# A change to a kernel

A Trainium2 kernel in raw Bass for eight cores. Each change is traced through the code before it is run; then its result is given, and at the end why.

## The inputs

From the reference program:

~~~python
D_MODEL = 1024
BATCH = 8
SEQ = 2048
DEPTH = 1
DEC_BATCH = 128
DEC_SEQ = 1
PAST_LEN = 16384
PAGE_SIZE = 128
D_A = D_MODEL
G_A = 8
D_B = D_MODEL
G_B = 8
DG_B = D_B // G_B
CHUNK = 128
CONV_W = 3
D_FF = 2816
P_DIM = 256
N_IN = 3 * D_A + 2 * D_B + 2 * D_MODEL
EPS = 1e-6
kernel_name = "hybrid_shortconv_gmlp_convffn_step"
def setup_inputs(seed: int = 0) -> dict:
    key = jax.random.key(seed)
    ks = jax.random.split(key, 24)
    f32 = jnp.float32
    def nrm(k, shape, scale):
        return jax.random.normal(k, shape, f32) * scale
    def gain(k, shape):
        return 1.0 + 0.05 * jax.random.normal(k, shape, f32)
    return {
        "x_prompt": nrm(ks[0], (BATCH, SEQ, D_MODEL), 1.0),
        "x_sample": nrm(ks[1], (DEC_BATCH, DEC_SEQ, D_MODEL), 1.0),
        "p_prompt": nrm(ks[2], (DEPTH, BATCH, SEQ, P_DIM), 1.0),
        "p_sample": nrm(ks[3], (DEPTH, DEC_BATCH, DEC_SEQ, P_DIM), 1.0),
        "state_conv_a": nrm(ks[4], (DEPTH, DEC_BATCH, CONV_W - 1, D_A), 1.0),
        "state_conv_ffn": nrm(ks[5], (DEPTH, DEC_BATCH, CONV_W - 1, 2 * D_FF), 1.0),
        "g_mix": gain(ks[6], (DEPTH, D_MODEL)),
        "w_in": nrm(ks[7], (DEPTH, D_MODEL, N_IN), D_MODEL ** -0.5),
        "w_conv_a": nrm(ks[8], (DEPTH, CONV_W, D_A), CONV_W ** -0.5),
        "w_out_a": nrm(ks[9], (DEPTH, D_A, D_MODEL), D_A ** -0.5),
        "g_v": gain(ks[10], (DEPTH, D_B)),
        "w_spatial": nrm(ks[11], (DEPTH, G_B, CHUNK, CHUNK), CHUNK ** -0.5),
        "b_spatial": 1.0 + 0.05 * jax.random.normal(ks[12], (DEPTH, G_B, CHUNK), f32),
        "w_out_b": nrm(ks[13], (DEPTH, D_B, D_MODEL), D_B ** -0.5),
        "w_o": nrm(ks[14], (DEPTH, D_MODEL, D_MODEL), 0.5 * D_MODEL ** -0.5),
        "g_ffn": gain(ks[15], (DEPTH, D_MODEL)),
        "w_up": nrm(ks[16], (DEPTH, D_MODEL, 2 * D_FF), D_MODEL ** -0.5),
        "w_conv_ffn": nrm(ks[17], (DEPTH, CONV_W, 2 * D_FF), CONV_W ** -0.5),
        "w_down": nrm(ks[18], (DEPTH, D_FF, D_MODEL), 0.5 * D_FF ** -0.5),
        "g_ple": gain(ks[19], (DEPTH, D_MODEL)),
        "w_ple_gate": nrm(ks[20], (DEPTH, D_MODEL, D_MODEL), D_MODEL ** -0.5),
        "w_ple": nrm(ks[21], (DEPTH, P_DIM, D_MODEL), P_DIM ** -0.5),
        "g_final": gain(ks[22], (D_MODEL,)),
    }
~~~

## The kernel

This version passes the check below. Parts that the changes do not touch are left out, as marked.

~~~python
import contextlib
import itertools
import numpy as np
import concourse.bass as bass
import concourse.mybir as mybir
from concourse.bass_utils import run_bass_kernel_spmd
F32 = mybir.dt.float32
BF16 = mybir.dt.bfloat16
AF = mybir.ActivationFunctionType
ALU = mybir.AluOpType
D = 1024
SEQ = 2048
NS = 16
DFF = 2816
NIN = 7168
PD = 256
EPS = 1e-6
NCORES = 8
TT = 1040
WB = 1044
NCST = 128 + 56 + 132 + 8
def slab_items():
# ... lines 23 to 44 left out
ITEMS = slab_items()
ITEM_W = {"w256": 256, "w512": 512, "ple": 1024}
ITEM_OFF = list(itertools.accumulate([128 * nk * ITEM_W[kind] for kind, _, _, nk, _ in ITEMS], initial=0))
NWPK = ITEM_OFF[-1]
class Prog:
    ENGS = ("pe", "act", "dve", "pool", "sp")
    def __init__(self):
        self.ops = {e: [] for e in self.ENGS}
        self.ticket = {e: 0 for e in self.ENGS}
        self.pending = {e: False for e in self.ENGS}
        self.last_write = {}
        self.readers = {}
        self.known = {e: {} for e in self.ENGS}
        self.dma_count = {}
# ... lines 59 to 83 left out
    def _register(self, tok, reads, writes):
        for r in reads:
            d = self.readers.setdefault(r, {})
            if d.get(tok[0], 0) < tok[1]:
                d[tok[0]] = tok[1]
        for w in writes:
            self.last_write[w] = tok
            self.readers[w] = {}
    @staticmethod
    def _flat(seq):
        out = []
        for x in seq:
            if isinstance(x, list):
                out.extend(x)
            else:
                out.append(x)
        return out
    def op(self, eng, fn, reads=(), writes=(), signal=True):
        reads = self._flat(reads); writes = self._flat(writes)
        waits = self._deps(eng, reads, writes)
        if signal:
            self.ticket[eng] += 1
            tok = (eng, self.ticket[eng])
            self.pending[eng] = False
        else:
            tok = (eng, self.ticket[eng] + 1)
            self.pending[eng] = True
        self.ops[eng].append((fn, waits, ("eng", eng) if signal else None))
        self._register(tok, reads, writes)
        return tok
    def dma(self, eng, fn, sem, reads=(), writes=(), tok_override=None):
        reads = self._flat(reads); writes = self._flat(writes)
        waits = self._deps(eng, reads, writes)
        self.dma_count[sem] = self.dma_count.get(sem, 0) + 1
        tok = tok_override or (sem, 16 * self.dma_count[sem])
        self.ops[eng].append((fn, waits, ("dma", sem)))
        self._register(tok, reads, writes)
        return tok
    def final_wait(self, eng, toks):
        deps = {}
        for k, v in toks:
            deps[k] = max(deps.get(k, 0), v)
        self.ops[eng].append((None, list(deps.items()), None))
    def sem_names(self):
        names = set(self.ENGS)
        names.update(self.dma_count.keys())
        return sorted(names)
    def emit(self, block, sems):
        engmap = {"pe": block.tensor, "act": block.scalar, "dve": block.vector,
                  "pool": block.gpsimd, "sp": block.sync}
        for e in self.ENGS:
            ops = self.ops[e]
            if not ops:
                continue
            assert not self.pending[e], e
            def body(engine, ops=ops):
                for fn, waits, sig in ops:
                    for k, v in waits:
                        engine.wait_ge(sems[k], v)
                    if fn is None:
                        continue
                    ins = fn(engine)
                    if sig is not None:
                        if sig[0] == "eng":
                            ins.then_inc(sems[sig[1]], 1)
                        else:
                            ins.then_inc(sems[sig[1]], 16)
            engmap[e](body)
class Rot:
    def __init__(self, items):
        self.items = items
        self.i = 0
        self.held = set()
    def get(self, hold=False):
        while True:
            q = self.i % len(self.items)
            self.i += 1
            if q not in self.held:
                break
        if hold:
            self.held.add(q)
        return self.items[q]
    def free(self, res):
        self.held = {q for q in self.held if self.items[q][1] != res}
def bc_mid(ap, reps):
    p = [list(x) for x in ap.ap]
    return bass.AP(ap.tensor, ap.offset, [p[0], [0, reps], p[1]])
def bc_last(ap, reps):
    p = [list(x) for x in ap.ap]
    return bass.AP(ap.tensor, ap.offset, [p[0], p[1], [0, reps]])
def build_program():
    nc = bass.Bass("TRN2", target_bir_lowering=False)
    P = Prog()
    def din(name, shape):
        return nc.dram_tensor(name, list(shape), F32, kind="ExternalInput").ap()
    def dout(name, shape):
        return nc.dram_tensor(name, list(shape), F32, kind="ExternalOutput").ap()
# ... lines 181 to 192 left out
    with es:
        def sb(name, shape, dt):
            return es.enter_context(nc.sbuf_tensor("s_" + name, list(shape), dt))
        h = sb("h", [128, 8, D], F32)
        hs = sb("hs", [128, 8, NS], F32)
        xn = sb("xn", [128, 8, TT], BF16)
        R1 = sb("R1", [128, 9216 + 2 * 8 * TT], BF16)
        vn3 = R1[:, 0:9216].rearrange("p (t f) -> p t f", t=9)
        m3 = R1[:, 0:8 * TT].rearrange("p (k t) -> p k t", k=8)
# ... lines 202 to 206 left out
        xst = [R1f[:, top - D:top]] + [R1f[:, 4608 + (t - 1) * D:4608 + t * D] for t in range(1, 8)]
        pT = sb("pT", [128, 2, TT], BF16)
        ring = sb("ring", [128, 8, 2048], BF16)
        cst = sb("cst", [128, NCST], F32)
        idf = cst[:, 0:128]; cols1 = cst[:, 128:184]; wcfT = cst[:, 184:316]; w00 = cst[:, 316:324]
        idb = sb("idb", [128, 128], BF16)
        ones = sb("ones", [128, 128], BF16)
        WsT = sb("WsT", [128, 8, 128], BF16)
        Ds = sb("Ds", [16, 8, 16], BF16)
        bbcw = sb("bbcw", [128, 1024], F32)
        bbc = bbcw[:, :].rearrange("p (j t) -> p j t", j=8)
        gvbc = sb("gvbc", [128, 1024], F32)
        gfbc = sb("gfbc", [128, 1024], F32)
        carry_a = sb("carry_a", [128, 2, 8], F32)
        carry_f = sb("carry_f", [128, 2, 44], F32)
        corr = sb("corr", [128, 44, 2], F32)
        saT = sb("saT", [128, NS, 2, 8], F32)
        sfT = sb("sfT", [128, NS, 2, 44], F32)
        sacca = sb("sacca", [128, 8, NS], F32)
        saccf = sb("saccf", [128, 44, NS], F32)
        st_ss = sb("st_ss", [128, 96], F32)
        st_r = sb("st_r", [128, 96], F32)
        mhalf = sb("mhalf", [128, NS], F32)
        epsc = sb("epsc", [128, 1], F32)
        rsS = sb("rsS", [128, 2, NS], F32)
        xnbs = [sb(f"xnb{i}", [128, 1024], BF16) for i in range(6)]
        wides = [sb(f"wd{i}", [128, WB], F32) for i in range(8)]
        PS = es.enter_context(nc.psum_tensor("pq", [128, 4096], F32))
        wideR = Rot([(wides[i], [("wd", i, 0), ("wd", i, 1)]) for i in range(8)])
        xnbR = Rot([(xnbs[i], ("xnb", i)) for i in range(6)])
        class PsRot:
            def __init__(self):
                self.i = 0
                self.held = set()
            def get(self, n=1, hold=False):
                for d in range(16):
                    s = (self.i + d) % 8
                    if s + n <= 8 and not any(b in self.held for b in range(s, s + n)):
                        break
                else:
                    raise RuntimeError("no psum banks")
                self.i = (s + n) % 8
                if hold:
                    self.held.update(range(s, s + n))
                return PS[:, s * 512:(s + n) * 512], [("ps", b) for b in range(s, s + n)]
            def free(self, res):
                for r in res:
                    self.held.discard(r[1])
            def at(self, s, n=1):
                return PS[:, s * 512:(s + n) * 512], [("ps", b) for b in range(s, s + n)]
        psR = PsRot()
        tp_ctr = [0]
        def tp_bank():
            tp_ctr[0] += 1
            return psR.at(6 + tp_ctr[0] % 2)
        stat_ctr = [0]
        def stat():
            i = stat_ctr[0]
            stat_ctr[0] += 1
            assert i < 96
            return i
        def gcols(gi):
            return cols1[:, gi * 8:gi * 8 + 8]
        def wca(tap, j):
            return cols1[:, 32 + tap * 8 + j: 32 + tap * 8 + j + 1]
        def wcf(tap, c):
            return wcfT[:, tap * 44 + c: tap * 44 + c + 1]
        def MM(out, lhsT, rhs, start, stop, reads, writes, signal):
            P.op("pe", lambda e: e.matmul(out, lhsT=lhsT, rhs=rhs, start=start, stop=stop),
                 reads=reads, writes=writes, signal=signal)
        def TP(out, in_, ident, reads, writes, signal):
            P.op("pe", lambda e: e.transpose(out=out, in_=in_, identity=ident), reads=reads, writes=writes, signal=signal)
        def ACTV(out, in_, func, reads, writes, **kw):
            P.op("act", lambda e: e.activation(out=out, in_=in_, func=func, **kw), reads=reads, writes=writes)
        def ACP(out, in_, reads, writes):
            P.op("act", lambda e: e.copy(out=out, in_=in_), reads=reads, writes=writes)
        def TTT(eng, out, in0, in1, op, reads, writes):
            P.op(eng, lambda e: e.tensor_tensor(out=out, in0=in0, in1=in1, op=op), reads=reads, writes=writes)
        def STT(out, in0, scalar, in1, op0, op1, reads, writes):
            P.op("dve", lambda e: e.scalar_tensor_tensor(out=out, in0=in0, scalar=scalar, in1=in1, op0=op0, op1=op1),
                 reads=reads, writes=writes)
        def CPY(eng, out, in_, reads, writes):
            P.op(eng, lambda e: e.tensor_copy(out=out, in_=in_), reads=reads, writes=writes)
        outs_tok = []
        def store(dst, src, sem, src_res):
            outs_tok.append(P.dma("sp", (lambda e: e.dma_start(out=dst, in_=src)), sem, reads=[src_res]))
        def sem_of(res):
            return "st%d" % res[0][1]
        all_items = ITEMS + ITEMS
        NIT = len(all_items)
        class Ring:
            def __init__(self):
                self.next_load = 0
                self.limit = 1
                self.slot_ptr = 0
                self.occupant = [None] * 8
                self.released = set()
                self.item_slot = {}
            def _try_load(self):
# ... lines 306 to 310 left out
                s = self.slot_ptr
                if ns == 2 and s % 2 == 1:
                    s = (s + 1) % 8
                for q in range(ns):
                    occ = self.occupant[(s + q) % 8]
                    if occ is not None and occ not in self.released:
                        return False
                width = ITEM_W[kind]
                flat = ring[:, s:s + ns, :].rearrange("p a b -> p (a b)")
                land = flat[:, 0:nk * width]
                dst = land.rearrange("p (k n) -> p k n", k=nk)
                o = ITEM_OFF[i % len(ITEMS)]
                wsrc = wpk_d[o:o + 128 * nk * width].rearrange("(p l) -> p l", p=128)
                res = [("ring", (s + q) % 8) for q in range(ns)]
                P.dma("pool", (lambda e: e.dma_start(out=land, in_=wsrc)), f"wr{s}", writes=res)
                for q in range(ns):
                    self.occupant[(s + q) % 8] = i
# ... lines 328 to 331 left out
            def prefetch(self):
                while self._try_load():
                    pass
            def release(self, i):
                self.released.add(i)
                self.prefetch()
        R = Ring()
        item_ctr = [0]
        def next_item():
            i = item_ctr[0]
            item_ctr[0] += 1
            R.prefetch()
            assert i in R.item_slot, (i, R.next_load)
            dst, res = R.item_slot[i]
            return i, dst, res
        def load(dst, src, sem, writes, eng="sp", reads=()):
            P.dma(eng, (lambda e: e.dma_start(out=dst, in_=src)), sem, reads=reads, writes=writes)
        def load_h(pss, t, after=()):
            r0 = pss * 1024 + t * 128
            P.dma("sp", (lambda e: e.dma_start(out=h[:, t, :], in_=x_d[r0:r0 + 128, :])), f"xh{t}", reads=after, writes=[("h", t)])
        def load_xst(t):
            r0 = 1024 + t * 128
            P.dma("sp", (lambda e: e.dma_start(out=xst[t], in_=x_d[r0:r0 + 128, :])), f"xq{t}",
                  reads=["R1busy"], writes=[("xst", t)])
        load(cst[:, :], cst_d[:, :], "ldcst", ["cst"], eng="act")
        load_h(0, 0)
        load_h(0, 1)
        P.op("pool", lambda e: e.memset(mhalf[:], -0.5), writes=["mhalf"])
        P.op("pool", lambda e: e.memset(epsc[:], EPS), writes=["epsc"])
        R.prefetch()
        v0r = R.item_slot[0][1]
        for t, after in ((2, [("h", 0)]), (3, v0r), (4, [("h", 1)] + v0r), (5, [("h", 2)]), (6, [("h", 3)]), (7, [("h", 4)])):
            load_h(0, t, after)
        P.op("pool", lambda e: e.memset(ones[:], 1.0 / 1024.0), writes=["ones"])
        P.op("pool", lambda e: e.memset(carry_a[:], 0.0), writes=[("carry_a", j) for j in range(8)])
        ACTV(st_r[:, 95:96], mhalf[:, 0:1], AF.Gelu_apprx_tanh, ["mhalf"], [("rr", 95)])
        CPY("dve", idb[:], idf, ["cst"], ["idb"])
        P.op("dve", lambda e: e.tensor_scalar_mul(out=cols1[:, 8:32], in0=cols1[:, 8:32], scalar1=0.5), reads=["cst"], writes=["cst"])
        def setup_loads():
            rd = [("vn", 7)]
            load(gvbc[:], g_v.partition_broadcast(128), "ldgv", ["gvbc"], reads=rd)
            stg = [wideR.get(hold=True) for _ in range(2)]
            load(stg[0][0][:, 0:1024], w_spatial[:, :], "ldws", [stg[0][1]])
            load(stg[1][0][:, 0:128], tri_d[:, :], "ldtri", [stg[1][1]])
# ... lines 376 to 379 left out
            load(gfbc[:], g_final.partition_broadcast(128), "ldgf", ["gfbc"])
            P.op("dve", lambda e: e.tensor_scalar_mul(out=gfbc[:], in0=gfbc[:], scalar1=0.5), reads=["gfbc"], writes=["gfbc"])
            return stg
        def setup_spatial(stg):
            (ws, wsr), (tr, trr) = stg
            TTT("dve", WsT[:], ws[:, 0:1024].rearrange("p (j t) -> p j t", j=8), bc_mid(tr[:, 0:128], 8), ALU.mult, [wsr, trr], ["WsT"])
            for j in range(8):
                P.op("dve", lambda e, j=j: e.tensor_scalar_mul(out=Ds[:, j, :], in0=idf[0:16, 0:16], scalar1=w00[0:16, j:j + 1]),
                     reads=["cst"], writes=["Ds"])
            wideR.free(wsr)
            wideR.free(trr)
        def sumsq(src, reads, junk, junk_res, rows, scale=1.0 / 32.0):
            si = stat()
            ACTV(junk, src, AF.Square, reads, [junk_res, ("ss", si)], scale=scale, accum_out=st_ss[0:rows, si:si + 1])
            return si
        def rstd_col(si, rows):
            ss = st_ss[0:rows, si:si + 1]
            TTT("pool", ss, ss, epsc[0:rows, 0:1], ALU.add, [("ss", si), "epsc"], [("ss", si)])
            TTT("pool", st_r[0:rows, si:si + 1], ss, mhalf[0:rows, 0:1], ALU.pow, [("ss", si), "mhalf"], [("rr", si)])
        class TileNorm:
            def __init__(self, src, src_res, rows, col0, tile, gi, eng="dve", junk=None):
                self.src, self.src_res, self.rows, self.col0, self.tile, self.gi = src, src_res, rows, col0, tile, gi
                self.eng, self.junk = eng, junk
                self.xb = None
            def take(self):
                if self.xb is None:
                    self.xb, self.xbr = xnbR.get(hold=True)
            def sq(self):
                if self.junk is None:
                    self.take()
                    junk, jres = self.xb, self.xbr
                else:
                    junk, jres = self.junk
                self.si = sumsq(self.src, [self.src_res], junk[0:self.rows, 0:D], jres, self.rows, 1.0 / 64.0 if self.gi else 1.0 / 32.0)
                rstd_col(self.si, self.rows)
            def scale(self):
                self.take()
                out, r = self.xb[0:self.rows, :], st_r[0:self.rows, self.si:self.si + 1]
                rd = [self.src_res, ("rr", self.si)]
                if self.eng == "act":
                    ACTV(out, self.src, AF.Identity, rd, [self.xbr], scale=r)
                else:
                    P.op("dve", lambda e: e.tensor_scalar_mul(out=out, in0=self.src, scalar1=r), reads=rd, writes=[self.xbr])
            def tp(self, bank=None):
                pz, pzr = bank if bank is not None else tp_bank()
                pzb = pz.bitcast(BF16)
                r = self.rows
                for k in range(8):
                    TP(pzb[:, k * r:(k + 1) * r], self.xb[0:r, k * 128:(k + 1) * 128], idb[0:r, 0:r], [self.xbr, "idb"], pzr, k == 7)
                TTT("dve", xn[:, :, self.col0:self.col0 + r], pzb[:, 0:8 * r].rearrange("p (k t) -> p k t", k=8),
                    bc_last(gcols(self.gi), r), ALU.mult, pzr + ["cst"], [("xn", self.tile)])
                xnbR.free(self.xbr)
        class Pipe:
            def __init__(self):
                self.q = []
                self.unscaled = []
            def push(self, tn):
                tn.sq()
                self.scale()
                self.unscaled.append(tn)
                self.q.append(tn)
            def scale(self):
                while self.unscaled:
                    self.unscaled.pop(0).scale()
            def pop_tp(self, bank=None):
                self.q.pop(0).tp(bank)
        def xtiles(c0, n):
            return [("xn", t) for t in range(c0 // 128, (c0 + n - 1) // 128 + 1)]
        def proj(pt, ptr, wv, wres, u, src, src_res, c0, n):
            for k in range(8):
                MM(pt[:, 0:n], wv[:, k, u * 128:(u + 1) * 128], src[:, k, c0:c0 + n], k == 0, k == 7, wres + src_res, ptr, k == 7)
        def sample_sq(scale=0.5):
            sq, sqr = xnbR.get()
            sq3 = sq[:, 0:8 * NS].rearrange("p (k s) -> p k s", k=8)
            ACTV(sq3, hs[:, :, :], AF.Square, ["hs"], [sqr], scale=scale)
            return sq3, sqr
        def sample_norm(gi, out, sqp, bank):
            sq3, sqr = sqp
            pz, pzr = bank
            for k in range(8):
                MM(pz[:, 0:NS], ones[:], sq3[:, k, :], k == 0, k == 7, [sqr, "ones"], pzr, k == 7)
            P.op("dve", lambda e: e.tensor_scalar_add(out=rsS[:, 0, :], in0=pz[:, 0:NS], scalar1=EPS), reads=pzr, writes=["rsS0"])
            TTT("pool", rsS[:, 1, :], rsS[:, 0, :], mhalf[:, :], ALU.pow, ["rsS0", "mhalf"], ["rsS1"])
            wd, wdr = wideR.get(hold=True)
            t3 = wd[:, 0:8 * NS].rearrange("p (k s) -> p k s", k=8)
            def finish():
                TTT("dve", t3, hs[:, :, :], bc_mid(rsS[:, 1, :], 8), ALU.mult, ["hs", "rsS1"], [wdr])
                dst, dst_res = (t3, [wdr]) if out is None else out
                TTT("dve", dst, t3, bc_last(gcols(gi), NS), ALU.mult, [wdr, "cst"], dst_res)
                wideR.free(wdr)
                return wd, wdr
            return finish
        pipeA = Pipe()
        def A_push(pss, t):
            if pss == 0:
                pipeA.push(TileNorm(h[:, t, :], ("h", t), 128, t * 128, t, 0))
            else:
                pipeA.push(TileNorm(xst[t], ("xst", t), 128, t * 128, t, 0, "act"))
        vit = {}
        v_si = {}
        b_ctr = [0]
        def B_mm(pss, half, t):
            if half not in vit:
                vit[half] = next_item()
            _, wv, wres = vit[half]
            rows = NS if t == 8 else 128
            pz, pzr = psR.at(b_ctr[0] % 6)
            b_ctr[0] += 1
            for k in range(8):
                MM(pz[0:rows, :], xn[:, k, t * 128:t * 128 + rows], wv[:, k, :], k == 0, k == 7, wres + [("xn", t)], pzr, k == 7)
            ACTV(vn3[0:rows, t, half * 512:(half + 1) * 512], pz[0:rows, :], AF.Gelu_apprx_tanh, pzr, [("vn", t)])
            if half == 1:
                jk, jkr = xnbR.get()
                v_si[t] = sumsq(vn3[0:rows, t, :], [("vn", t)], jk[0:rows, :], jkr, rows)
                rstd_col(v_si[t], rows)
        def V_norm(pss, t):
            rows = NS if t == 8 else 128
            si = v_si[t]
            if pss == 1 and t >= 7:
                ob, obr = wideR.get()
                STT(ob[0:rows, 0:D], vn3[0:rows, t, :], st_r[0:rows, si:si + 1], gvbc[0:rows, :], ALU.mult, ALU.mult,
                    [("vn", t), ("rr", si), "gvbc"], [obr])
                store(cv_d[:, :] if t == 7 else cvs_d[:, :], ob[0:rows, 0:D], sem_of(obr), obr)
            STT(vn3[0:rows, t, :], vn3[0:rows, t, :], st_r[0:rows, si:si + 1], gvbc[0:rows, :], ALU.mult, ALU.mult,
                [("vn", t), ("rr", si), "gvbc"], [("vn", t)])
        heads = []
        for t in range(8):
            jk, jkr = wideR.get()
            heads.append(TileNorm(h[:, t, :], ("h", t), 128, t * 128, t, 0, junk=(jk[:, 0:512].bitcast(BF16), jkr)))
            heads[t].sq()
            if t == 5:
                R.limit = 2
                R.prefetch()
        R.limit = NIT
# ... lines 514 to 528 left out
        for half in range(2):
            R.release(vit.pop(half)[0])
        for pss in range(2):
            samp = pss == 1
            if samp:
                blocks = [(0, 347), (347, 347), (694, 346)]
            else:
                blocks = [(0, 512), (512, 512)]
            NB = len(blocks)
            ntile = 9 if samp else 8
            vjobs = [8] * (ntile - 8) + list(range(8))
            for jp in range(4):
# ... lines 541 to 543 left out
                for u in range(2):
                    j = jp * 2 + u
                    tx, txr = wideR.get(); cx, cxr = wideR.get()
                    if pss == 0:
                        P.op("pool", lambda e, cx=cx: e.memset(cx[:, 0:2], 0.0), writes=[cxr])
                    else:
                        CPY("pool", cx[:, 0:2], carry_a[:, :, j], [("carry_a", j)], [cxr])
                    for bi, (c0, n) in enumerate(blocks):
                        pX, pXr = psR.get()
                        proj(pX, pXr, wx, wxr, u, xn, xtiles(c0, n), c0, n)
                        ACP(tx[:, c0:c0 + n], pX[:, 0:n], pXr, [txr])
                    for bi, (c0, n) in enumerate(blocks):
                        pC, pCr = psR.get()
                        proj(pC, pCr, wc, wcr, u, xn, xtiles(c0, n), c0, n)
                        TTT("dve", cx[:, 2 + c0:2 + c0 + n], pC[:, 0:n], tx[:, c0:c0 + n], ALU.mult, pCr + [txr], [cxr])
                    CPY("pool", carry_a[:, :, j], cx[:, 1024:1026], [cxr], [("carry_a", j)])
                    ACTV(tx[:, 0:1024], cx[:, 0:1024], AF.Identity, [cxr, "cst"], [txr], scale=wca(0, j))
                    STT(tx[:, 0:1024], cx[:, 1:1025], wca(1, j), tx[:, 0:1024], ALU.mult, ALU.add, [cxr, txr, "cst"], [txr])
                    STT(tx[:, 0:1024], cx[:, 2:1026], wca(2, j), tx[:, 0:1024], ALU.mult, ALU.add, [cxr, txr, "cst"], [txr])
                    if samp:
                        STT(tx[:, 1024:1040], cx[:, 1026:1042], wca(2, j), sacca[:, j, :], ALU.mult, ALU.add,
                            [cxr, "sacca", "cst"], [txr])
                        CPY("pool", saT[:, :, 1, j], cx[:, 1026:1042], [cxr, "saT"], [("saTo", j)])
                    for bi, (c0, n) in enumerate(blocks):
                        pB, pBr = psR.get()
                        proj(pB, pBr, wb, wbr, u, xn, xtiles(c0, n), c0, n)
                        TTT("dve", ab[:, j, c0:c0 + n], pB[:, 0:n], tx[:, c0:c0 + n], ALU.mult, pBr + [txr], [("ab", j, bi)])
                    for _ in range(2 if j >= 1 else 0):
                        if vjobs:
                            V_norm(pss, vjobs.pop(0))
                    if pss == 0 and j == 4:
                        setup_spatial(stg)
                R.release(ix); R.release(ic); R.release(ib)
            for jp in range(4):
                iu, wu, wur = next_item()
                for u in range(2):
# ... lines 580 to 589 left out
                    TTT("dve", ts_[:, 0:1024].rearrange("p (a t) -> p a t", a=8), pS.rearrange("p (a t) -> p a t", a=8),
                        bc_mid(bbc[:, j, :], 8), ALU.add, pSr + ["bbc"], [tsr])
                    TTT("dve", us[:, j, 0:1024], ts_[:, 0:1024], tu[:, 0:1024], ALU.mult, [tsr, tur], [("us", j)])
                    if samp:
                        pq, pqr = psR.get()
                        MM(pq[:, 0:NS], vn3[0:NS, 8, j * 128:(j + 1) * 128], Ds[:, j, :], True, True, [("vn", 8), "Ds"], pqr, True)
                        STT(us[:, j, 1024:1040], pq[:, 0:NS], bbc[:, j, 0:1], tu[:, 1024:1040], ALU.add, ALU.mult,
                            pqr + [tur, "bbc"], [("us", j)])
                R.release(iu)
            if pss == 0:
                def wv(o, n):
                    return bc_last(o, n)
# ... lines 602 to 605 left out
                TTT("dve", t13, sv[1], wv(cols1[:, 40:48], NS), ALU.mult, ["saT", "cst"], [t1r])
                TTT("dve", sacca[:], sacca[:], t13, ALU.add, ["sacca", t1r], ["sacca"])
                fv = [sfT[:, :, r, :].rearrange("p s c -> p c s") for r in range(2)]
                t2, t2r = wideR.get()
                t23 = t2[:, 0:44 * NS].rearrange("p (c s) -> p c s", c=44)
                TTT("dve", saccf[:], fv[0], wv(wcfT[:, 0:44], NS), ALU.mult, ["sfT", "cst"], ["saccf"])
                TTT("dve", t23, fv[1], wv(wcfT[:, 44:88], NS), ALU.mult, ["sfT", "cst"], [t2r])
                TTT("dve", saccf[:], saccf[:], t23, ALU.add, ["saccf", t2r], ["saccf"])
                CPY("pool", saT[:, :, 0, :], saT[:, :, 1, :], ["saT", "sacca"], ["saT"])
                CPY("pool", sfT[:, :, 0, :], sfT[:, :, 1, :], ["sfT", "saccf"], ["sfT"])
            else:
                store(ca_d[:, :], carry_a[:].rearrange("p r j -> p (r j)"), "stca", [("carry_a", j) for j in range(8)])
                store(cas_d[:, :], saT[:].rearrange("p s r j -> p (s r j)"), "stcas", ["saT"] + [("saTo", j) for j in range(8)])
            P.dma("pool", (lambda e, pss=pss: e.dma_start(out=pT[:, :, 0:1024], in_=p_d[:, :, pss * 1024:(pss + 1) * 1024])),
                  "pl", writes=[("pT", 0)])
            if samp:
                P.dma("pool", (lambda e: e.dma_start(out=pT[:, :, 1024:1040], in_=ps_d[:, :, :])), "pls", writes=[("pT", 2)])
            for ip in range(4):
                iga, wga, wgar = next_item()
# ... lines 625 to 687 left out
            def up_mm(pp, ppr, wv_, wvr, u, q):
                proj(pp[:, q * 512:(q + 1) * 512], [ppr[q]], wv_, wvr, u, xn, xtiles(q * 512, 512), q * 512, 512)
            def up_conv(pp, ppr, cc):
                acc, accr = wideR.get()
                a = acc[:, 0:1024]
                ACTV(a, pp, AF.Identity, ppr + ["cst"], [accr], scale=wcf(2, cc))
                ACP(carry_f[:, :, cc], pp[:, 1022:1024], ppr + (["corr"] if pss == 1 else []), [("carry_f", cc)])
                STT(a[:, 1:1024], pp[:, 0:1023], wcf(1, cc), a[:, 1:1024], ALU.mult, ALU.add,
                    ppr + [accr, "cst", ("carry_f", cc)], [accr])
                STT(a[:, 2:1024], pp[:, 0:1022], wcf(0, cc), a[:, 2:1024], ALU.mult, ALU.add, ppr + [accr, "cst"], [accr])
                if pss == 1:
                    TTT("dve", a[:, 0:2], a[:, 0:2], corr[:, cc, :], ALU.add, [accr, "corr"], [accr])
                return a, accr
            def up_gate(c, fa, fb):
                def run():
                    ACTV(fa[0], fa[0], AF.Gelu_apprx_tanh, [fa[1]], [fa[1]])
                    TTT("pool", act[:, c, 0:1024], fa[0], fb[0], ALU.mult, [fa[1], fb[1]], [("act", c)])
                return run
            def up_sample(c, wa, war, wb, wbr, u):
                pz, pzr = psR.at(6)
                proj(pz, pzr, wa, war, u, xn, [("xn", 8)], 1024, NS)
                proj(pz[:, NS:2 * NS], pzr, wb, wbr, u, xn, [("xn", 8)], 1024, NS)
                o = sfT[:, 0, 1, c:c + 1]
                dst = bass.AP(o.tensor, o.offset, [[NS * 2 * 44, 128], [22, 2], [88, NS]])
                ACP(dst, pz[:, 0:2 * NS].rearrange("p (a s) -> p a s", a=2), pzr + ["sfT"], [("sfTo", c), ("sfTo", c + 22)])
            npair = 3 if samp else 4
            pair_ctr = [0]
            def new_pair():
                q = pair_ctr[0] % npair
                pair_ctr[0] += 1
                return psR.at(2 * q, 2)
            for cp in range(11):
                ia, wa, war = next_item()
                ib_, wb, wbr = next_item()
                pairs = {}
                if cp == 0 and samp:
                    order = [(0, "a", 0), "T6", (0, "b", 0), (1, "a", 0), "T7", "S0", "S1", (0, "a", 1), (0, "b", 1), "E0",
                             (1, "a", 1), (1, "b", 0), (1, "b", 1), "E1"]
# ... lines 726 to 728 left out
                else:
                    order = [(0, "a", 0), (0, "a", 1), (0, "b", 0), (0, "b", 1), "E0", (1, "a", 0), (1, "a", 1), (1, "b", 0), (1, "b", 1), "E1"]
                    if samp:
                        order[5:5] = ["S0"]
                        order.append("S1")
                for o in order:
                    if o == "T6":
                        pipe.pop_tp(psR.at(6 if samp else 7))
                    elif o == "T7":
                        pipe.pop_tp(psR.at(7 if samp else 5))
                    elif o in ("S0", "S1"):
                        u = int(o[1])
# ... lines 741 to 756 left out
            deferred.pop()()
            if samp:
                accs = []
                for half in range(2):
# ... lines 761 to 763 left out
                    TTT("dve", t3, up_v, bc_last(wcfT[:, 88 + half * 22:88 + half * 22 + 22], NS), ALU.mult,
                        [("sfTo", c) for c in range(half * 22, half * 22 + 22)] + ["cst"], [t1r])
                    TTT("dve", t3, t3, saccf[:, half * 22:(half + 1) * 22, :], ALU.add, [t1r, "saccf"], [t1r])
                    accs.append((t3, t1r))
                (a3, a3r), (b3, b3r) = accs
                ACTV(a3, a3, AF.Gelu_apprx_tanh, [a3r], [a3r])
                TTT("dve", act[:, :, 1024:1040], a3, b3, ALU.mult, [a3r, b3r], [("act", "s")])
            pipe = Pipe()
            if samp:
                store(cf_d[:, :], carry_f[:].rearrange("p r c -> p (r c)"), "stcf", [("carry_f", c) for c in range(44)])
                store(cfs_d[:, :], sfT[:].rearrange("p s r c -> p (s r c)"), "stcfs", ["sfT"] + [("sfTo", c) for c in range(44)])
            for half in range(2):
                its = [next_item() for _ in range(3)]
                hc = slice(half * 512, (half + 1) * 512)
                for grp in range(2):
                    bk = [psR.at(grp * 4 + q) for q in range(4)]
                    if samp and grp == 1:
                        pHs, pHsr = psR.at(2)
                    for q in range(3):
                        _, wv_, wvr = its[q]
                        lo, hi = q * 8, min(22, q * 8 + 8)
                        for tt in range(4):
# ... lines 786 to 790 left out
                            if q == 2:
                                STT(h[:, t, hc], pp, 2.0, h[:, t, hc], ALU.mult, ALU.add, ppr + [("h", t)], [("h", t)])
                                if half == 1:
                                    pipe.push(TileNorm(h[:, t, :], ("h", t), 128, t * 128, t, 2))
                        if samp and grp == 1:
                            for i in range(4):
                                for c in range(lo, hi):
                                    MM(pHs[:, i * NS:(i + 1) * NS], wv_[:, c - lo, i * 128:(i + 1) * 128], act[:, c, 1024:1040],
                                       i == 0 and c == 0, i == 3 and c == 21, wvr + [("act", "s")],
                                       pHsr + (["R1busy"] if c == 21 else []), c == hi - 1)
                            if q == 2:
                                hh = hsf[:, half * 64:(half + 1) * 64]
                                STT(hh, pHs[:, 0:64], 2.0, hh, ALU.mult, ALU.add, pHsr + ["hs"], ["hs"])
                        if pss == 0 and half == 0:
                            if (grp, q) == (0, 2):
                                sqp = sample_sq(1.0)
# ... lines 807 to 819 left out
                            R.release(its[q][0])
            pipe.scale()
            if pss == 0:
                for t in range(8):
                    load_xst(t)
            if samp:
                sqp = sample_sq()
            if pss == 0:
                R.limit = len(ITEMS) + 2
            wg = [next_item() for _ in range(2)]
            ipl, wpl, wplr = next_item()
            def y_sq(rec):
                t, tg, tgr = rec
                jk, jkr = xnbR.get()
                si = sumsq(tg[:, 0:D], [tgr], jk[:, :], jkr, 128, 1.0 / 64.0)
                rstd_col(si, 128)
                return (t, tg, tgr, si)
            def y_out(rec):
                t, tg, tgr, si = rec
                STT(tg[:, 0:D], tg[:, 0:D], st_r[:, si:si + 1], gfbc[:, :], ALU.mult, ALU.mult, [tgr, ("rr", si), "gfbc"], [tgr])
                store(y_d[pss * 1024 + t * 128:pss * 1024 + (t + 1) * 128, :], tg[:, 0:D], sem_of(tgr), tgr)
            def sample_I(i0, i1):
                for i in range(i0, i1):
                    for k in range(8):
                        MM(pIs[:, i * NS:(i + 1) * NS], wg[i // 4][1][:, k, (i % 4) * 128:(i % 4 + 1) * 128], xn[:, k, 1024:1040], k == 0, k == 7,
                           wg[i // 4][2] + [("xn", 8)], pIsr, k == 7)
                    for k in range(2):
                        MM(pIs[:, 128 + i * NS:128 + (i + 1) * NS], wpl[:, k, i * 128:(i + 1) * 128], pT[:, k, 1024:1040], k == 0, k == 1,
                           wplr + [("pT", 2)], pIsr, k == 1)
            def sample_tail():
                tg, tgr = wideR.get()
                ACTV(tg[:, 0:128], pIs[:, 0:128], AF.Tanh, pIsr, [tgr], scale=0.5)
                STT(tg[:, 0:128], tg[:, 0:128], 1.0, pIs[:, 128:256], ALU.add, ALU.mult, [tgr] + pIsr, [tgr])
                TTT("dve", hsf, tg[:, 0:128], hsf, ALU.add, [tgr, "hs"], ["hs"])
                return sample_sq()
            def y_last(tg, tgr, pG, pGr, pE, pEr, t):
                si = [stat(), stat()]
                hcs = [slice(0, 512), slice(512, 1024)]
                for half in range(2):
                    hc, r = hcs[half], tgr[half]
                    ACTV(tg[:, hc], pG[:, hc], AF.Tanh, [pGr[half]], [r], scale=0.5)
                    STT(tg[:, hc], tg[:, hc], 1.0, pE[:, hc], ALU.add, ALU.mult, [r, pEr[half]], [r])
                    TTT("dve", tg[:, hc], tg[:, hc], h[:, t, hc], ALU.add, [r, ("h", t)], [r])
                    yield
                for half in range(2):
                    hc, r = hcs[half], tgr[half]
                    ss = st_ss[:, si[half]:si[half] + 1]
                    jk, jkr = xnbR.get()
                    ACTV(jk[:, hc], tg[:, hc], AF.Square, [r], [jkr, ("ss", si[half])], scale=1.0 / 64.0, accum_out=ss)
                    more, mres = (epsc[:, 0:1], "epsc") if half == 0 else (st_ss[:, si[0]:si[0] + 1], ("ss", si[0]))
                    TTT("pool", ss, ss, more, ALU.add, [("ss", si[half]), mres], [("ss", si[half])])
                TTT("pool", st_r[:, si[1]:si[1] + 1], st_ss[:, si[1]:si[1] + 1], mhalf[:, 0:1], ALU.pow,
                    [("ss", si[1]), "mhalf"], [("rr", si[1])])
                yield
                for half in range(2):
                    hc, r = hcs[half], tgr[half]
                    STT(tg[:, hc], tg[:, hc], st_r[:, si[1]:si[1] + 1], gfbc[:, hc], ALU.mult, ALU.mult, [r, ("rr", si[1]), "gfbc"], [r])
                    store(y_d[pss * 1024 + t * 128:pss * 1024 + (t + 1) * 128, hc], tg[:, hc], "sty%d" % half, [r])
            pr = [0]
            def pair():
                pr[0] += 1
                return psR.at(2 * ((pr[0] - 1) % 3), 2)
            plus = []
            normed = []
            for t in range(8):
                tr = slice(t * 128, (t + 1) * 128)
                pG, pGr = pair()
                pE, pEr = pair()
                last = samp and t == 7
                if last:
                    tg, tgr = wideR.get()
# ... lines 891 to 899 left out
                if last:
                    yl = y_last(tg, tgr, pG, pGr, pE, pEr, t)
                    next(yl)
                    normed.append(y_sq(plus.pop()))
                    next(yl)
                    next(yl)
                    while normed:
                        y_out(normed.pop(0))
                    for _ in yl:
                        pass
                    break
                if t < 4:
                    pipe.pop_tp(psR.at(6))
                tg, tgr = wideR.get()
                ACTV(tg[:, 0:D], pG, AF.Tanh, pGr, [tgr], scale=0.5)
                if plus:
                    normed.append(y_sq(plus.pop()))
                STT(tg[:, 0:D], tg[:, 0:D], 1.0, pE, ALU.add, ALU.mult, [tgr] + pEr, [tgr])
                TTT("dve" if samp and t >= 4 else "pool", tg[:, 0:D], tg[:, 0:D], h[:, t, :], ALU.add, [tgr, ("h", t)], [tgr])
                if pss == 0:
                    load_h(1, t)
                plus.append((t, tg, tgr))
                if len(normed) > 1:
                    y_out(normed.pop(0))
                if pss == 0 and t > 0:
                    A_push(1, t - 1)
                    if len(pipeA.q) > 2:
                        pipeA.pop_tp(psR.at(7) if t < 5 else None)
                if samp:
                    if t == 0:
                        s_fin = sample_norm(2, (xn[:, :, 1024:1040], [("xn", 8)]), sqp, psR.at(7))
                    if t == 1:
                        s_fin()
                    if t in (2, 3):
                        pIs, pIsr = psR.at(7)
                        sample_I((t - 2) * 4, (t - 2) * 4 + 4)
                    if t == 3:
                        sqp = sample_tail()
# ... lines 938 to 945 left out
            if pss == 0:
                A_push(1, 7)
                normed.append(y_sq(plus.pop()))
                B_mm(1, 0, 8)
                pipeA.scale()
                B_mm(1, 0, 0)
                for t in range(1, 8):
                    if pipeA.q and t in (1, 2, 4):
                        pipeA.pop_tp()
                    if normed:
                        y_out(normed.pop(0))
                    B_mm(1, 0, t)
                    if t == 4:
                        R.limit = NIT
                        R.prefetch()
                for t in [8] + list(range(8)):
                    B_mm(1, 1, t)
                for half in range(2):
                    R.release(vit.pop(half)[0])
        P.final_wait("sp", outs_tok)
        sems = {n: es.enter_context(nc.semaphore(n)) for n in P.sem_names()}
        with nc.Block() as block:
            P.emit(block, sems)
    return nc
_CACHE = {}
def by_channel(a):
    n = a.shape[-1] // 128
    return a.reshape(-1, n, 128).transpose(2, 0, 1).reshape(128, -1)
def by_row(a, rows):
    return a.reshape(128, rows, -1).transpose(1, 2, 0).reshape(rows, -1)
def make_in_maps(x_prompt, x_sample, p_prompt, p_sample, state_conv_a, state_conv_ffn,
                 g_mix, w_in, w_conv_a, w_out_a, g_v, w_spatial, b_spatial, w_out_b, w_o,
                 g_ffn, w_up, w_conv_ffn, w_down, g_ple, w_ple_gate, w_ple, g_final):
    f = lambda a: np.ascontiguousarray(np.asarray(a, dtype=np.float32))
    by = lambda a: by_channel(np.asarray(a, dtype=np.float32))
    cst = np.concatenate([np.eye(128, dtype=np.float32), by(g_mix[0]), by(g_ffn[0]), by(g_ple[0]), by(g_final), by(w_conv_a[0]),
                          by(w_conv_ffn[0]), np.broadcast_to(np.asarray(w_spatial[0], dtype=np.float32)[:, 0, 0], (128, 8))], axis=1)
# ... lines 983 to 1024 left out
~~~

## The check

Each version is built for the chip and then run in the instruction-level simulator with its race detector on. The run must end, and the outputs must be finite and agree with the reference within bounds. A version can fail by a data race, a semaphore race, a deadlock, NaN or inf, wrong values, a read of memory that it has not written, or a refusal by the build. The simulator fills memory that was never written with NaN and refuses most reads of bytes that still belong to an earlier tile.

## Change 1, to the kernel above

~~~diff
--- before.py
+++ after.py
@@ -226,8 +226,7 @@
         saccf = sb("saccf", [128, 44, NS], F32)
         st_ss = sb("st_ss", [128, 96], F32)
         st_r = sb("st_r", [128, 96], F32)
-        mhalf = sb("mhalf", [128, NS], F32)
-        epsc = sb("epsc", [128, 1], F32)
+        mhalf = sb("mhalf", [128, 1], F32)
         rsS = sb("rsS", [128, 2, NS], F32)
         xnbs = [sb(f"xnb{i}", [128, 1024], BF16) for i in range(6)]
         wides = [sb(f"wd{i}", [128, WB], F32) for i in range(8)]
@@ -357,7 +356,6 @@
         load_h(0, 0)
         load_h(0, 1)
         P.op("pool", lambda e: e.memset(mhalf[:], -0.5), writes=["mhalf"])
-        P.op("pool", lambda e: e.memset(epsc[:], EPS), writes=["epsc"])
         R.prefetch()
         v0r = R.item_slot[0][1]
         for t, after in ((2, [("h", 0)]), (3, v0r), (4, [("h", 1)] + v0r), (5, [("h", 2)]), (6, [("h", 3)]), (7, [("h", 4)])):
@@ -393,9 +391,9 @@
             ACTV(junk, src, AF.Square, reads, [junk_res, ("ss", si)], scale=scale, accum_out=st_ss[0:rows, si:si + 1])
             return si
         def rstd_col(si, rows):
-            ss = st_ss[0:rows, si:si + 1]
-            TTT("pool", ss, ss, epsc[0:rows, 0:1], ALU.add, [("ss", si), "epsc"], [("ss", si)])
-            TTT("pool", st_r[0:rows, si:si + 1], ss, mhalf[0:rows, 0:1], ALU.pow, [("ss", si), "mhalf"], [("rr", si)])
+            ss, rr = st_ss[0:rows, si:si + 1], st_r[0:rows, si:si + 1]
+            P.op("pool", lambda e: e.tensor_scalar(out=rr, in0=ss, scalar1=EPS, scalar2=-0.5, op0=ALU.add, op1=ALU.pow),
+                 reads=[("ss", si)], writes=[("rr", si)])
         class TileNorm:
             def __init__(self, src, src_res, rows, col0, tile, gi, eng="dve", junk=None):
                 self.src, self.src_res, self.rows, self.col0, self.tile, self.gi = src, src_res, rows, col0, tile, gi
@@ -411,9 +409,9 @@
                 else:
                     junk, jres = self.junk
                 self.si = sumsq(self.src, [self.src_res], junk[0:self.rows, 0:D], jres, self.rows, 1.0 / 64.0 if self.gi else 1.0 / 32.0)
-                rstd_col(self.si, self.rows)
             def scale(self):
                 self.take()
+                rstd_col(self.si, self.rows)
                 out, r = self.xb[0:self.rows, :], st_r[0:self.rows, self.si:self.si + 1]
                 rd = [self.src_res, ("rr", self.si)]
                 if self.eng == "act":
@@ -458,8 +456,8 @@
             pz, pzr = bank
             for k in range(8):
                 MM(pz[:, 0:NS], ones[:], sq3[:, k, :], k == 0, k == 7, [sqr, "ones"], pzr, k == 7)
-            P.op("dve", lambda e: e.tensor_scalar_add(out=rsS[:, 0, :], in0=pz[:, 0:NS], scalar1=EPS), reads=pzr, writes=["rsS0"])
-            TTT("pool", rsS[:, 1, :], rsS[:, 0, :], mhalf[:, :], ALU.pow, ["rsS0", "mhalf"], ["rsS1"])
+            P.op("pool", lambda e: e.tensor_scalar(out=rsS[:, 1, :], in0=pz[:, 0:NS], scalar1=EPS, scalar2=-0.5, op0=ALU.add, op1=ALU.pow),
+                 reads=pzr, writes=["rsS1"])
             wd, wdr = wideR.get(hold=True)
             t3 = wd[:, 0:8 * NS].rearrange("p (k s) -> p k s", k=8)
             def finish():
@@ -491,10 +489,10 @@
             if half == 1:
                 jk, jkr = xnbR.get()
                 v_si[t] = sumsq(vn3[0:rows, t, :], [("vn", t)], jk[0:rows, :], jkr, rows)
-                rstd_col(v_si[t], rows)
         def V_norm(pss, t):
             rows = NS if t == 8 else 128
             si = v_si[t]
+            rstd_col(si, rows)
             if pss == 1 and t >= 7:
                 ob, obr = wideR.get()
                 STT(ob[0:rows, 0:D], vn3[0:rows, t, :], st_r[0:rows, si:si + 1], gvbc[0:rows, :], ALU.mult, ALU.mult,
@@ -832,10 +830,10 @@
                 t, tg, tgr = rec
                 jk, jkr = xnbR.get()
                 si = sumsq(tg[:, 0:D], [tgr], jk[:, :], jkr, 128, 1.0 / 64.0)
-                rstd_col(si, 128)
                 return (t, tg, tgr, si)
             def y_out(rec):
                 t, tg, tgr, si = rec
+                rstd_col(si, 128)
                 STT(tg[:, 0:D], tg[:, 0:D], st_r[:, si:si + 1], gfbc[:, :], ALU.mult, ALU.mult, [tgr, ("rr", si), "gfbc"], [tgr])
                 store(y_d[pss * 1024 + t * 128:pss * 1024 + (t + 1) * 128, :], tg[:, 0:D], sem_of(tgr), tgr)
             def sample_I(i0, i1):
@@ -866,11 +864,12 @@
                     ss = st_ss[:, si[half]:si[half] + 1]
                     jk, jkr = xnbR.get()
                     ACTV(jk[:, hc], tg[:, hc], AF.Square, [r], [jkr, ("ss", si[half])], scale=1.0 / 64.0, accum_out=ss)
-                    more, mres = (epsc[:, 0:1], "epsc") if half == 0 else (st_ss[:, si[0]:si[0] + 1], ("ss", si[0]))
-                    TTT("pool", ss, ss, more, ALU.add, [("ss", si[half]), mres], [("ss", si[half])])
-                TTT("pool", st_r[:, si[1]:si[1] + 1], st_ss[:, si[1]:si[1] + 1], mhalf[:, 0:1], ALU.pow,
-                    [("ss", si[1]), "mhalf"], [("rr", si[1])])
+                    if half == 0:
+                        P.op("dve", lambda e, ss=ss: e.tensor_scalar_add(out=ss, in0=ss, scalar1=EPS), reads=[("ss", si[0])], writes=[("ss", si[0])])
                 yield
+                s0, s1, rr = st_ss[:, si[0]:si[0] + 1], st_ss[:, si[1]:si[1] + 1], st_r[:, si[1]:si[1] + 1]
+                P.op("pool", lambda e: e.tensor_scalar(out=rr, in0=s1, scalar1=s0, scalar2=-0.5, op0=ALU.add, op1=ALU.pow),
+                     reads=[("ss", si[0]), ("ss", si[1])], writes=[("rr", si[1])])
                 for half in range(2):
                     hc, r = hcs[half], tgr[half]
                     STT(tg[:, hc], tg[:, hc], st_r[:, si[1]:si[1] + 1], gfbc[:, hc], ALU.mult, ALU.mult, [r, ("rr", si[1]), "gfbc"], [r])
@@ -916,8 +915,6 @@
                     normed.append(y_sq(plus.pop()))
                 STT(tg[:, 0:D], tg[:, 0:D], 1.0, pE, ALU.add, ALU.mult, [tgr] + pEr, [tgr])
                 TTT("dve" if samp and t >= 4 else "pool", tg[:, 0:D], tg[:, 0:D], h[:, t, :], ALU.add, [tgr, ("h", t)], [tgr])
-                if pss == 0:
-                    load_h(1, t)
                 plus.append((t, tg, tgr))
                 if len(normed) > 1:
                     y_out(normed.pop(0))
@@ -960,6 +957,8 @@
                         R.prefetch()
                 for t in [8] + list(range(8)):
                     B_mm(1, 1, t)
+                    if t < 8:
+                        load_h(1, t)
                 for half in range(2):
                     R.release(vit.pop(half)[0])
         P.final_wait("sp", outs_tok)
~~~

### Trace

**Step 1. The hunks, in order.**
- `mhalf` shrinks from `[128, NS]` to `[128, 1]`; `epsc` (SBUF) disappears.
- The Pool memset of `epsc` disappears.
- `rstd_col`: two Pool `tensor_tensor` ops become one Pool `tensor_scalar` (add EPS, pow -0.5), reading `st_ss` and writing `st_r`.
- `TileNorm`: the `rstd_col` call moves from `sq` to `scale`.
- `sample_norm`: a DVE add (`pz` to `rsS[:,0,:]`) plus a Pool pow become one Pool `tensor_scalar` with `in0=pz[:, 0:NS]`, writing `rsS[:,1,:]`.
- `B_mm` to `V_norm`, and `y_sq` to `y_out`: the `rstd_col` call moves.
- `y_last`: EPS is added to half 0 by a DVE op; after the second `yield` one Pool `tensor_scalar` takes `s0` as a per-partition scalar.
- `load_h(1, t)` moves from the loop over t to after each `B_mm(1, 1, t)`.

**Step 2. `mhalf` and `epsc`: does a reader remain?**
The printed reads of `mhalf` after the change come down to `ACTV(st_r[:, 95:96], mhalf[:, 0:1], ...)`, one column, which the Pool memset writes under `"mhalf"`. The wide read `mhalf[:, :]` was in `sample_norm` and is gone. The printed uses of `epsc` were in `rstd_col` and `y_last`, both rewritten. Whether a left-out line names `epsc` cannot be seen. SBUF use goes down.

**Step 3. `rstd_col`: operands and closure.**
`ss` and `rr` are `[rows, 1]` fp32 views of `st_ss` and `st_r`, both SBUF, so Pool may touch them. The lambda captures locals of one call, so nothing rebinds them before `emit`. `reads=[("ss", si)]` gives the wait on the `ACTV` whose `accum_out` filled that column, and `writes=[("rr", si)]` gives the consumer its wait. The arithmetic is still (ss + EPS)^-0.5. The intermediate column is no longer overwritten, so a second call with one `si` would not add EPS twice.

**Step 4. The moved `rstd_col` calls: is `("rr", si)` written before it is read?**
- `TileNorm.scale` calls it after `take()` and before the op with `rd = [self.src_res, ("rr", self.si)]`. `Pipe.push` runs `tn.sq()` first, so `self.si` exists.
- `V_norm` takes `si = v_si[t]`, calls `rstd_col(si, rows)`, then issues both STTs that read `("rr", si)`. For t = 8 rows is 16, for the others 128, equal to the rows in `B_mm`.
- `y_out` unpacks `si` and calls it before its STT.
In each the Pool write is recorded before the read.

**Step 5. `sample_norm`: where does the new Pool operand live?**
The new line is `P.op("pool", lambda e: e.tensor_scalar(out=rsS[:, 1, :], in0=pz[:, 0:NS], ...), reads=pzr, ...)`. `pz, pzr = bank`, and the printed call is `sample_norm(2, (xn[:, :, 1024:1040], [("xn", 8)]), sqp, psR.at(7))`.

`psR.at(7)` returns `PS[:, 3584:4096]` with `[("ps", 7)]`, and `PS` comes from `nc.psum_tensor("pq", [128, 4096], F32)`. The eight `MM(pz[:, 0:NS], ones[:], ...)` calls write it just before. So `in0` is 16 fp32 columns of PSUM bank 7, and the engine is `block.gpsimd` through `engmap`.

The Trainium skill's PSUM page states that GpSimd has no PSUM read or write port and that a GpSimd op with a PSUM operand fails the BIR verifier of the compiler back end. In the old version the DVE `tensor_scalar_add` moved the PSUM values into `rsS[:, 0, :]`, and Pool read only SBUF. That hop was what made the Pool pow legal.

**Step 6. Is that instruction really emitted?**
The printed call stands under `if samp:` and `if t == 0:` in the last loop, with `samp = pss == 1`. The loop `for pss in range(2)` reaches pss = 1 at build time, and t = 0 always runs. The instruction is in the program on every build. Semaphores cannot help: `reads=pzr` orders it after the matmuls, but ordering gives Pool no path to PSUM.

**Step 7. `y_last`: sums and operands.**
For half 0, column s0 gets EPS on DVE after the ScalarE square, through `("ss", si[0])`. For half 1 nothing is added. After the `yield`, Pool computes (s1 + s0)^-0.5, which equals the old (ss1 + ss0 + EPS)^-0.5. All three operands are SBUF `[128, 1]` columns and both `ss` names are in `reads`. `ss=ss` is bound as a default, so the loop variable does no harm. The generator is still resumed past the second `yield` by `for _ in yl`.

**Step 8. The moved `load_h(1, t)`: who still needs the old `h`?**
The last printed pass-0 reader of `h[:, t, :]` is the add `TTT(..., h[:, t, :], ALU.add, [tgr, ("h", t)], ...)`, recorded before the load. `P.dma` with `writes=[("h", t)]` carries the wait on that reader. `A_push(1, t)` reads `xst[t]`, not `h`. The first printed pass-1 use is the STT into `h[:, t, hc]` after the up projection, recorded later. The new loop visits 8, 0..7, and `if t < 8` loads each of the eight tiles once. No load is lost.

**Step 9. Weighing.**
The statistics, `y_last` and `load_h` changes close on printed lines. The fused op in `sample_norm` hands PSUM bank 7 to GpSimd, which is illegal on every schedule and is met before any instruction runs. The forecast is that the build refuses the kernel at that operand.

Verdict before the run: the build refuses it (chance of passing: 3 in 100).

### Result

The version was refused by the build.

~~~text
AssertionError: tensor_scalar on nc.gpsimd: op0=add and op1=pow must each be one of bypass, add, subtract, mult, max, min, is_equal, is_gt, is_ge, is_le, is_lt, the Pool engine's TENSOR_SCALAR op set (neuron-cc: NCC_IXCG966 "Instruction engine check failed (Pool)"; a bit-vector op pair is a Vector-engine-only form there, NCC_IBIR766). not_equal and the bit-vector ops run on nc.vector.tensor_scalar; divide, pow, mod and abs_max on neither engine's tensor_scalar
  line 967, in build_program: P.emit(block, sems)
  line 151, in emit: engmap[e](body)
  line 145, in body: ins = fn(engine)
  line 395, in <lambda>: P.op("pool", lambda e: e.tensor_scalar(out=rr, in0=ss, scalar1=EPS, scalar2=-0.5, op0=ALU.add, op1=ALU.pow),
~~~

## Trying a fix

The message refuses `tensor_scalar` on Pool with `op0=add` and `op1=pow`: `pow` is absent from Pool's listed set and, it adds, available on neither engine's `tensor_scalar`. The frame in `<lambda>` at line 395 is the fused line in `rstd_col`, which replaced two accepted `tensor_tensor` ops. The change writes the same pair in `sample_norm`, with step 5's PSUM operand besides, and in `y_last`. A repair has to take `pow` through Pool's `tensor_tensor` with `mhalf` as exponent, and put the addition in an op of its own. EPS can remain an immediate on DVE, so `epsc` stays deleted and `rstd_col` keeps one Pool op. `sample_norm` needs its DVE hop out of PSUM, and its `[128, NS]` pow needs `mhalf` NS columns wide again.

~~~diff
--- before.py
+++ after.py
@@ -227,5 +227,5 @@
         st_ss = sb("st_ss", [128, 96], F32)
         st_r = sb("st_r", [128, 96], F32)
-        mhalf = sb("mhalf", [128, 1], F32)
+        mhalf = sb("mhalf", [128, NS], F32)
         rsS = sb("rsS", [128, 2, NS], F32)
         xnbs = [sb(f"xnb{i}", [128, 1024], BF16) for i in range(6)]
@@ -393,6 +393,6 @@
         def rstd_col(si, rows):
             ss, rr = st_ss[0:rows, si:si + 1], st_r[0:rows, si:si + 1]
-            P.op("pool", lambda e: e.tensor_scalar(out=rr, in0=ss, scalar1=EPS, scalar2=-0.5, op0=ALU.add, op1=ALU.pow),
-                 reads=[("ss", si)], writes=[("rr", si)])
+            P.op("dve", lambda e: e.tensor_scalar_add(out=rr, in0=ss, scalar1=EPS), reads=[("ss", si)], writes=[("rr", si)])
+            TTT("pool", rr, rr, mhalf[0:rows, 0:1], ALU.pow, [("rr", si), "mhalf"], [("rr", si)])
         class TileNorm:
             def __init__(self, src, src_res, rows, col0, tile, gi, eng="dve", junk=None):
@@ -457,6 +457,6 @@
             for k in range(8):
                 MM(pz[:, 0:NS], ones[:], sq3[:, k, :], k == 0, k == 7, [sqr, "ones"], pzr, k == 7)
-            P.op("pool", lambda e: e.tensor_scalar(out=rsS[:, 1, :], in0=pz[:, 0:NS], scalar1=EPS, scalar2=-0.5, op0=ALU.add, op1=ALU.pow),
-                 reads=pzr, writes=["rsS1"])
+            P.op("dve", lambda e: e.tensor_scalar_add(out=rsS[:, 0, :], in0=pz[:, 0:NS], scalar1=EPS), reads=pzr, writes=["rsS0"])
+            TTT("pool", rsS[:, 1, :], rsS[:, 0, :], mhalf[:, :], ALU.pow, ["rsS0", "mhalf"], ["rsS1"])
             wd, wdr = wideR.get(hold=True)
             t3 = wd[:, 0:8 * NS].rearrange("p (k s) -> p k s", k=8)
@@ -869,6 +869,6 @@
                 yield
                 s0, s1, rr = st_ss[:, si[0]:si[0] + 1], st_ss[:, si[1]:si[1] + 1], st_r[:, si[1]:si[1] + 1]
-                P.op("pool", lambda e: e.tensor_scalar(out=rr, in0=s1, scalar1=s0, scalar2=-0.5, op0=ALU.add, op1=ALU.pow),
-                     reads=[("ss", si[0]), ("ss", si[1])], writes=[("rr", si[1])])
+                TTT("pool", rr, s1, s0, ALU.add, [("ss", si[0]), ("ss", si[1])], [("rr", si[1])])
+                TTT("pool", rr, rr, mhalf[:, 0:1], ALU.pow, [("rr", si[1]), "mhalf"], [("rr", si[1])])
                 for half in range(2):
                     hc, r = hcs[half], tgr[half]
~~~

Every printed `pow` becomes a Pool `tensor_tensor` on SBUF, a form the passing kernel used, and the additions use DVE `tensor_scalar_add` or Pool `tensor_tensor`, also proven there. The new DVE to Pool hand-over in `rstd_col` is carried by `("rr", si)`, and its waits name only ops recorded earlier, so no cycle arises. `mhalf` grows back by 60 bytes per partition, within the old space. The remaining risk is a left-out user of `epsc` or of the moved calls, and the later `load_h`. Chance of passing: 90 in 100.

The patched version passed the check.

The pass confirms that `pow` is accepted in Pool's `tensor_tensor`; the patched version was not run on a chip. The patch cures the fault and keeps the deleted `epsc` and the moved calls, but gives up the fused ops. It takes back the `sample_norm` hunk and the narrower `mhalf` entirely. No run tested the `sample_norm` or `y_last` hunks alone. That a repair "has to take `pow` through Pool's `tensor_tensor`" is too strong, since the power could also be formed by other ops, such as a ScalarE `Sqrt` with a VectorE reciprocal. That the pow "needs `mhalf` NS columns wide again" is too strong: a zero-step view could serve. "no cycle arises" guesses at left-out `_deps`.

## Why change 1 failed

The rule comes from the build's message: both ops of a Pool `tensor_scalar` must be in that instruction's own op set, whatever the same engine accepts in `tensor_tensor`. Before the change these lines were protected because each power was an elementwise op of two SBUF tensors, with `mhalf` as the exponent, and each addition was an op of its own.

On a chip. The build refuses this version, so no program exists and nothing reaches a chip.

The trace in hindsight. The forecast was right. It reached the outcome by a wrong cause: step 5 decided on the PSUM operand in `sample_norm`, whereas the message names the op pair in `rstd_col`.

Step 3 checked the operands' memory ("so Pool may touch them"), the closure, the waits and the arithmetic, but did not check that `pow` is allowed in the instruction. Step 7 left the same pair in `y_last` unexamined. Step 9 is false where it says "The statistics, `y_last` and `load_h` changes close on printed lines": `rstd_col` and `y_last` each hold the refused pair. It is also false that the build refuses "at that operand", since the reported line has `in0=ss`, an SBUF column. The last sentence of step 5, on the hop, tells only part: the hop made the operand legal, but the old pow was also legal because it was a `tensor_tensor`.

The PSUM fault that step 5 named was not tested. Emission stopped at an earlier Pool op, so this build never came to the op of `sample_norm`. The patched version does not have it, because DVE reads `pz` there.

To carry over. When two elementwise ops are fused into one `tensor_scalar`, check each of `op0` and `op1` against the op set of that instruction on that engine, as well as where the operands live. An op that was accepted in `tensor_tensor` on Pool, as `pow` was here, may be refused in `tensor_scalar`.
